# A change to a kernel

A Trainium2 kernel in raw Bass. Each change is traced through the code before it is run; then its result is given, and at the end why.

## The inputs

From the reference program:

~~~python
D_MODEL = 1024
BATCH = 1
SEQ = 128
DEPTH = 2
DEC_BATCH = 1
DEC_SEQ = 512
PAST_LEN = 128
GRID_W = 64
N_HEADS = 8
HEAD_K = 128
HEAD_V = 128
HK = N_HEADS * HEAD_K
HV = N_HEADS * HEAD_V
QKV_W = 2 * HK + HV
N_PROJ = QKV_W + HV + 4 * N_HEADS
CONV_K = 5
CHUNK = 64
POOL_WINDOWS = (2, 4, 8, 16)
N_POOL_GROUPS = 4
GC = D_MODEL // N_POOL_GROUPS
D_FF = 2816
N_EXPERTS = 8
TOP_K = 2
D_FF_E = 1408
N_DN = (DEPTH + 1) // 2
N_POOL = DEPTH // 2
N_DENSE = (DEPTH + 1) // 2
N_MOE = DEPTH // 2
ALPHA = (2.0 * DEPTH) ** 0.25
BETA_INIT = (8.0 * DEPTH) ** -0.25
EPS = 1e-6
kernel_name = 'hybrid_deltanet_pool_dit_step'
_drawn_inputs = setup_inputs
def setup_inputs(seed: int = 0) -> dict:
    key = jax.random.key(seed)
    ks = jax.random.split(key, 32)
    f32 = jnp.float32
    def nrm(k, shape, s):
        return jax.random.normal(k, shape, f32) * s
    dt = jnp.exp(jax.random.uniform(ks[12], (N_DN, 2, N_HEADS), f32, math.log(1e-3), math.log(1e-1)))
    return {
        'x_prompt': nrm(ks[0], (BATCH, SEQ, D_MODEL), 1.0),
        'x_sample': nrm(ks[1], (DEC_BATCH, DEC_SEQ, D_MODEL), 1.0),
        'state_dn': nrm(ks[2], (DEC_BATCH, N_DN, 2, N_HEADS, HEAD_K, HEAD_V), 0.1),
        'c': nrm(ks[3], (DEC_BATCH, D_MODEL), 1.0),
        'c_ctx': nrm(ks[4], (D_MODEL,), 1.0),
        'ada_w': nrm(ks[5], (DEPTH, D_MODEL, 6 * D_MODEL), 0.5 * D_MODEL ** -0.5),
        'ada_b': nrm(ks[6], (DEPTH, 6 * D_MODEL), 0.02),
        'ln_g': 1.0 + nrm(ks[7], (DEPTH, 2, D_MODEL), 0.02),
        'ln_b': nrm(ks[8], (DEPTH, 2, D_MODEL), 0.02),
        'dn_w_in': nrm(ks[9], (N_DN, D_MODEL, N_PROJ), D_MODEL ** -0.5),
        'dn_conv': nrm(ks[10], (N_DN, CONV_K, QKV_W), CONV_K ** -0.5),
        'dn_a_log': jnp.log(jax.random.uniform(ks[11], (N_DN, 2, N_HEADS), f32, 1.0, 16.0)),
        'dn_dt_bias': dt + jnp.log(-jnp.expm1(-dt)),
        'dn_norm_g': 1.0 + nrm(ks[13], (N_DN, HEAD_V), 0.02),
        'dn_w_out': nrm(ks[14], (N_DN, HV, D_MODEL), HV ** -0.5 * BETA_INIT),
        'pool_w': nrm(ks[15], (N_POOL, N_POOL_GROUPS, GC, GC), GC ** -0.5 * BETA_INIT),
        'pool_b': nrm(ks[16], (N_POOL, D_MODEL), 0.02),
        'pool_scale': 1.0 + nrm(ks[17], (N_POOL, D_MODEL), 0.02),
        'ffn_w_gu': nrm(ks[18], (N_DENSE, D_MODEL, 2 * D_FF), D_MODEL ** -0.5),
        'ffn_w_down': nrm(ks[19], (N_DENSE, D_FF, D_MODEL), D_FF ** -0.5 * BETA_INIT),
        'moe_router': nrm(ks[20], (N_MOE, D_MODEL, N_EXPERTS), D_MODEL ** -0.5),
        'moe_w_gu': nrm(ks[21], (N_MOE, N_EXPERTS, D_MODEL, 2 * D_FF_E), D_MODEL ** -0.5),
        'moe_w_down': nrm(ks[22], (N_MOE, N_EXPERTS, D_FF_E, D_MODEL), D_FF_E ** -0.5 * BETA_INIT),
    }
def setup_inputs(seed=0):
    import zlib
    import numpy as np
    out = dict(_drawn_inputs(seed))
    spreads = {}
    factors = {'state_dn': 8.0, 'dn_norm_g': 8.0, 'pool_b': 8.0, 'pool_scale': 8.0}
    for name, (base, spread) in spreads.items():
        noise = np.random.default_rng([zlib.crc32(name.encode()), seed]).standard_normal(out[name].shape)
        drawn = base * np.exp(spread * noise) if base else spread * noise
        out[name] = __import__('jax').numpy.asarray(drawn.astype(out[name].dtype))
    for name, factor in factors.items():
        out[name] = (out[name] * factor).astype(out[name].dtype)
    return out
~~~

## The kernel

This version passes the check below. Parts that the changes do not touch are left out, as marked.

~~~python
from contextlib import ExitStack
import numpy as np
import concourse.bass as bass
from concourse import mybir
F32 = mybir.dt.float32
F32R = mybir.dt.float32r
I32 = mybir.dt.int32
U32 = mybir.dt.uint32
ALU = mybir.AluOpType
ACT = mybir.ActivationFunctionType
AX = mybir.AxisListType
P = 128
D = 1024
KD = D // P
T = 5
NT = T * P
H = 8
FE = 1408
KF = FE // P
GRID_W = 64
WINDOWS = (2, 4, 8, 16)
ALPHA = (2.0 * 2) ** 0.25
EPS = 1e-6
RING = 3
LEVELS = 7
SLOTS = 18
HALVES = 4
IDENT, LT, ONES = range(3)
POOL = 3
N_CONST = POOL + 2 * len(WINDOWS)
LE, GE, GT = range(N_CONST, N_CONST + 3)
LEVEL = GT + 1
N_ALL = LEVEL + 2 * LEVELS
def shape_constants():
    r = np.arange(P)[:, None]
    c = np.arange(P)[None, :]
    m = np.zeros((P, N_ALL, P), np.float32)
    m[:, IDENT] = r == c
    m[:, LE] = r <= c
    m[:, GE] = r >= c
    m[:, LT] = r < c
    m[:, GT] = r > c
    m[:, ONES] = 1.0
    for lv in range(LEVELS):
        s = 1 << lv
        off = (r // (2 * s) == c // (2 * s)) & (r % (2 * s) >= s) & (c % (2 * s) < s)
        m[:, LEVEL + lv] = off
        m[:, LEVEL + LEVELS + lv] = off.T
    for kind, seg in enumerate((P, GRID_W)):
        for g, w in enumerate(WINDOWS):
            for t in range(P):
                base = t // seg * seg
                lo, hi = max(t - w // 2, base), min(t - w // 2 + w, base + seg)
                m[lo:hi, POOL + kind * len(WINDOWS) + g, t] = 1.0 / (hi - lo)
                m[t, POOL + kind * len(WINDOWS) + g, t] -= 1.0
    return m
class Ring:
    def __init__(self):
        self.base = 0
    def slot(self, k):
        return (self.base + k) % RING
    def loaded(self, k, i=0, per=0):
        return 32 * ((self.base + k) // RING + 1) + i * (32 * (per // RING))
    def freed(self, k, i=0, per=0):
        return 2 * (self.base + k + 1) + i * (2 * per)
def split_count(k, s, e=0):
    return 2 * k + s + 1 + 2 * RING + e * 36
def half_rows(k, s):
    return 1 if k in (14, 17) and s == 1 else 2
def backbone(nc, A, out_prompt, out_sample, out_state, mod_dram, h_dram, xs_dram, ys_dram, xpark):
    with ExitStack() as ctx:
        def sb(name, shape, dt=F32):
            return ctx.enter_context(nc.sbuf_tensor(name, shape, dt))
        def sem(name):
            return ctx.enter_context(nc.semaphore(name))
# ... lines 76 to 102 left out
        def stage():
            return ctx_all.enter_context(ExitStack())
# ... lines 105 to 109 left out
        zeros = sb("zeros", [P, D])
# ... lines 111 to 113 left out
        scratch = sb("scratch", [P, 11556])
# ... lines 115 to 137 left out
        xs_stage = x
        def carve(buf, off, n, **dims):
            ap = buf[:, off:off + n]
            if not dims:
                return ap
            names = " ".join(dims)
            return ap.rearrange(f"p ({names}) -> p {names}", **dims)
        early = xT[0:2, :, :].rearrange("p k t -> p (k t)")
        brow = early[:, 0:1536].rearrange("p (b n) -> p b n", b=3)
        mrow = early[:, 1536:3072].rearrange("p (b n) -> p b n", b=3)
        oT = carve(big, 0, H * NT, h=H, t=NT)
        vn_t = carve(big, H * NT, 3 * NT, c=3, t=NT)
        cbuf = carve(scratch, 0, 3 * 648, c=3, t=648)
        offd = carve(scratch, 0, 2 * NT, d=2, t=NT)
        cv = carve(scratch, 1944, 3 * 644, c=3, t=644)
        vt = carve(scratch, 1944, 2 * NT, d=2, t=NT)
        sq = carve(scratch, 3876, 2 * NT, d=2, t=NT)
        inv = sq
        invT = carve(scratch, 5156, 2 * NT, d=2, t=NT)
        qkT = carve(scratch, 6436, 2 * NT, d=2, t=NT)
# ... lines 158 to 161 left out
        R = gm
        rowsf = dnrows[:, :]
        ex = rowsf[:, 0:4 * NT].rearrange("p (j t) -> p j t", j=4)
        def per_tile(ap):
            return ap.rearrange("p (t c) -> p t c", t=T)
        qTk = rowsf[:, 4 * NT:6 * NT].rearrange("p (j t) -> p j t", j=2)
        modc = [modcol[:, 0, :], modcol[:, 1, :]]
        def u_all(d):
            return vt[:, d, :]
        def wT(d):
            return inv[:, d, :]
        def kdec(d):
            return ex[:, 2 * d, :]
        PP = [ctx.enter_context(nc.psum_tensor(f"pp{i}", [P, 1024], F32)) for i in range(4)]
        def bank(i):
            return PP[i // 2][:, 512 * (i % 2):512 * (i % 2) + 512]
        names = """consts_in x_in small_in cond_ps cond_ready mod_ps mod_row conv_ps conv_cols
            slot_free modcol_ps modcol_ready scp1_ready xt_ps xt_ready z_ps z_ready ab_ps gate_step
            gate_act cum_ps q_k_v_ps conv_in conv_step silu_done tok_ps sq_done v_ready ss_done rn_step
            qkn head_ps qkT_ready gram_ps gram_sb gm_ready decay_ps ex_ready a_step w_step inv_init
            off_ready vt_ps vt_sb upd_x_ps upd_y_ps inv_upd r_ready kdec_ready u_ps wt_ps u_sb wt_sb
            s_read_ps s_add_ps vn_ready o_upd s_upd sp_ready state_in state_out sqo_done sso_done
            rno_step og_step ogT_ps oT_ready res_ps res_step ln_step ln_rstd rows_in poolrows_in mrows_in
            hp_step poolT_ps poolT_sb pool_ps pool_step logit_ps route_step route_act final_out cbuf_zero
            pool_const gate_arg xs_zero slot_hi rowcount mrow1 hrow_ready h_out xs_scattered x_parked x_back hcol_ps hcol_ready rank_ps tbl_ready y_in comb_step""".split()
        S = {n: sem(n) for n in names}
        slot_loaded = [sem(f"slot_loaded{i}") for i in range(RING)]
# ... lines 189 to 191 left out
        F = [{n: sem(f"{n}{l}") for n in ("gu_ps", "sil_done", "h_done", "hT_ps", "hTh_ready", "hTl_ready",
# ... lines 193 to 195 left out
        yg_in = [sem(f"yg_in{t}") for t in range(T)]
        def cmat(m, n=0):
            buf, m = (cm, m) if m < N_CONST else (cmd, m - N_CONST)
            return buf[:, m:m + 1, :] if n else buf[:, m, :]
# ... lines 200 to 202 left out
        UNSPLIT = (ring_of[0].base, ring_of[0].base + 1)
        def hi_count(l, m, e=0):
            return (76 if l else 0) + m + 1 + e * 36
        ident = cm[:, IDENT, :]
        block = ctx.enter_context(nc.Block())
        c5 = lambda ap: ap.rearrange("p (a b) -> p a b", b=1) if False else ap
        def col_bc(ap):
            return ap.to_broadcast([P, T, P])
        def mat_bc(m):
            return cmat(m, 1).to_broadcast([P, T, P])
        AB0, SPA, SPB, G_, BETA, EG, EK, EL, BG, TMP, NA, T2 = range(12)
        def gcol(which, d, hd):
            return gates5[:, which, :, bass.ds(hd + 8 * d, 1)]
        LN_STEPS = 8
        ROUTE_SEL = 23
        @block.sync
        def _(sp):
# ... lines 220 to 224 left out
            sp.dma_start(convr[:, :], A["dn_conv"][0].rearrange("j (c p) -> (j c) p", p=P)).then_inc(S["small_in"], 16)
            def fill(k, parts, i=0, per=0, l=None):
                if l is None:
                    sp.wait_ge(S["slot_free"], ring.freed(k, i, per))
                else:
                    sp.wait_ge(slot_split[l], 2 * (k + 1) + i * (2 * per))
                for dst, src in parts(ring.slot(k)):
                    sp.dma_start(dst, src).then_inc(slot_loaded[ring.slot(k)], 16)
            def cols512(w, k0, nk, c0):
                wv = w.rearrange("(k p) n -> p k n", p=P)
                a = (nk + 1) // 2
                def parts(s):
                    return [(wring[:, s, 0:a, :], wv[:, k0:k0 + a, bass.ds(c0, 512)]),
                            (wring[:, s, a:nk, :], wv[:, k0 + a:k0 + nk, bass.ds(c0, 512)])]
                return parts
# ... lines 240 to 258 left out
                    def parts(s, c=c):
                        dst = wring[:, s, 0:2, :].rearrange("p a (b n) -> p (a b) n", n=P)
                        return [(dst[:, 4 * a:4 * a + 4, :], w_in[:, 4 * a:4 * a + 4, bass.ds(hd * P + D * c, P)])
                                for a in range(2)]
# ... lines 263 to 272 left out
                        def parts(s, j=j, w=w, a=a):
                            return [(wring[:, s, 0:4, w * u:w * u + w],
                                     gv[:, 4 * a:4 * a + 4, bass.ds(up_off[u] + 256 * j, w)]) for u in range(2)]
# ... lines 276 to 282 left out
            def read_ahead(l, w):
                for k in range(2):
                    sp.wait_ge(slot_split[l], 2 * (k + 1) + 36 * (8 if l else 2))
                    for dst, src in cols512(w, 4 * k, 4, 0)(ring.slot(k)):
                        sp.dma_start(dst, src).then_inc(slot_loaded[ring.slot(k)], 16)
                ring.base += 2
            def park(l):
                sp.wait_ge(S["slot_free"], 2 * UNSPLIT[l] + 2 * RING)
                sp.wait_ge(S["hrow_ready"], 2 * T * (1 + 2 * l))
                if l == 0:
                    sp.dma_start(h_dram.rearrange("(t p) d -> p t d", p=P), hrow[:, :, :]).then_inc(S["h_out"], 16)
                sp.dma_start(xpark.rearrange("(t p) d -> p t d", p=P), x[:, :, :]).then_inc(S["x_parked"], 16)
            def unpark(l):
                f = F[l]
                if l == 0:
                    last = 30
                else:
                    last = sp.value_load(tbl[0:1, 1, 9:10], min_val=9, max_val=SLOTS) * 2
                sp.wait_ge(f["xsT_ps"], last)
                sp.wait_ge(S["x_parked"], 16 * (l + 1))
                sp.dma_start(x[:, :, :], xpark.rearrange("(t p) d -> p t d", p=P)).then_inc(S["x_back"], 16)
# ... lines 304 to 310 left out
            def parts(s):
                dst = wring[:, s, :, :].rearrange("p a (b n) -> p (a b) n", n=256)
                return [(dst[:, 4 * a:4 * a + 4, :], wp[:, 4 * a:4 * a + 4, :]) for a in range(2)]
# ... lines 314 to 329 left out
        def _(pe):
            ring = Ring()
            pe.sem_inc(S["slot_free"], 2 * RING)
            def slot(k, i=0, per=0):
                pe.wait_ge(slot_loaded[ring.slot(k)], ring.loaded(k, i, per))
                return ring.slot(k)
            def gemm5(k, nk, lhs, c0, first, last, done, i=0, per=0, n=512, free=None):
                s = slot(k, i, per)
                for t in range(T):
                    if first and free is not None:
                        free(t)
                    for kk_ in range(nk):
                        mm = pe.matmul(bank(t)[:, 0:n], lhs(c0 + kk_, t), wring[:, s, kk_, 0:n],
                                       start=(first and kk_ == 0), stop=(last and kk_ == nk - 1))
                    if last:
                        mm.then_inc(done, 1)
                if not last:
                    mm.then_inc(S["slot_free"], 2)
# ... lines 348 to 373 left out
            def transpose_x():
                pe.wait_ge(S["x_in"], 32)
                for t in range(T):
                    if t >= 4:
                        pe.wait_ge(S["xt_ready"], 2 * (t - 3))
                    for k in range(KD):
                        mm = pe.transpose(PP[t % 4][:, k * P:(k + 1) * P], x[:, t, k * P:(k + 1) * P], ident)
                    mm.then_inc(S["xt_ps"], 1)
            pe.wait_ge(S["modcol_ready"], 2)
            transpose_x()
            def lhs_x(k, t):
                return xT[:, k, t * P:(t + 1) * P]
            def lhs_o(k, t):
                return oT[:, k, t * P:(t + 1) * P]
# ... lines 388 to 408 left out
            def tiles(j):
                return slice(j * P, (j + 1) * P)
            def mm5(dst, lhs, rhs, sig, n):
                for t in range(T):
                    mm = pe.matmul(dst[:, tiles(t)], lhs(t), rhs(t), start=True, stop=True)
                mm.then_inc(S[sig], 1)
            with pe.Fori(0, H) as hd:
# ... lines 416 to 426 left out
                for c in range(3):
                    pe.wait_ge(S["silu_done"], hd * 3 + (c + 1))
                    for t in range(T):
                        o = 0 if t == 0 else 132 + (t - 1) * P
                        mm = pe.transpose(PP[c][:, tiles(t)], cv[:, c, o:o + P], ident)
                    mm.then_inc(S["tok_ps"], 1)
                for c in range(2):
                    pe.wait_ge(S["qkn"], hd * 2 + (c + 1))
# ... lines 435 to 445 left out
                    if j >= 2:
                        pe.wait_ge(S["gram_sb"], hd * 2 + (j - 1))
                    pe.matmul(PP[j][:, 0:512], cmat(m), gm[:, j, 0:512], start=True, stop=True)
                    pe.matmul(PP[j][:, 512:NT], cmat(m), gm[:, j, 512:NT], start=True, stop=True)\
                        .then_inc(S["decay_ps"], 1)
                def vt_level(n):
                    d = n % 2
                    pe.wait_ge(S["off_ready"], hd * 14 + (n + 1))
                    if n < 2:
                        pe.wait_ge(S["inv_init"], hd * 4 + 4)
                        pe.wait_ge(S["ex_ready"], hd * 4 + 4)
                    else:
                        pe.wait_ge(S["inv_upd"], hd * 28 + 2 * (n - 1))
                    mm5(PP[d], lambda t: offd[:, d, tiles(t)], lambda t: invT[:, d, tiles(t)], "vt_ps", 1)
                def xy_level(n):
                    d = n % 2
                    pe.wait_ge(S["vt_sb"], hd * 14 + (n + 1))
                    mm5(PP[d], lambda t: inv[:, d, tiles(t)], lambda t: vt[:, d, tiles(t)], "upd_x_ps", 1)
                    mm5(PP[2 + d], lambda t: vt[:, d, tiles(t)], lambda t: inv[:, d, tiles(t)], "upd_y_ps", 1)
                for lv in range(LEVELS):
                    for d in range(2):
                        vt_level(2 * lv + d)
                    for d in range(2):
                        xy_level(2 * lv + d)
                for d in range(2):
                    pe.wait_ge(S["inv_upd"], hd * 28 + (26 + 2 * d))
                    pe.wait_ge(S["r_ready"], hd * 4 + 4)
                    mm5(PP[d], lambda t: invT[:, d, tiles(t)], lambda t: R[:, d, tiles(t)], "u_ps", 1)
                    mm5(PP[2 + d], lambda t: R[:, 2 + d, tiles(t)], lambda t: invT[:, d, tiles(t)], "wt_ps", 1)
                pe.wait_ge(S["u_sb"], hd * 2 + 2)
                pe.wait_ge(S["wt_sb"], hd * 2 + 2)
                pe.wait_ge(S["kdec_ready"], hd * 2 + 2)
                for k in range(T):
                    for d in range(2):
# ... lines 480 to 513 left out
                def xs_group(i, t, g, b):
                    pe.wait_ge(f["xTl_ready"], 2 * (i + t) + (g + 1))
                    for k in range(4):
                        mm = pe.transpose(bank(b)[:, k * P:(k + 1) * P],
                                          xs_stage[:, t, (4 * g + k) * P:(4 * g + k + 1) * P], ident)
                    mm.then_inc(f["xsT_ps"], 1)
                def h_group(q, j, t):
                    pe.wait_ge(f["h_done"], q + 1)
                    pe.wait_ge(f["hTl_ready"], q + 1)
                    for c in range(2 if j < 5 else 1):
                        mm = pe.transpose(bank(7)[:, c * P:(c + 1) * P], hbuf[:, t, c * P:(c + 1) * P], ident)
                    mm.then_inc(f["hT_ps"], 1)
                def nest(n, body, t=0):
                    body(t)
                    if t + 1 < T:
                        if isinstance(n, int):
                            nest(n, body, t + 1)
                        else:
                            with pe.If(n > t + 1):
                                nest(n, body, t + 1)
# ... lines 534 to 656 left out
        def _(pool):
# ... lines 658 to 661 left out
            def load_rows(n, layer, which, ln):
                for r in range(2):
                    pool.dma_start(rows[:, r, :], mod_dram[layer, r, which * D:(which + 1) * D].partition_broadcast(P))\
                        .then_inc(S["rows_in"], 16)
                pool.dma_start(rows[:, 2, :], A["ln_g"][layer, ln].partition_broadcast(P)).then_inc(S["rows_in"], 16)
                pool.dma_start(rows[:, 3, :], A["ln_b"][layer, ln].partition_broadcast(P)).then_inc(S["rows_in"], 16)
            def load_mod_rows(layer, sub):
                for r in range(2):
                    for i in range(2):
                        w = 3 * sub + 1 - i
                        pool.dma_start(mrows[:, 2 * i + r, :], mod_dram[layer, r, w * D:(w + 1) * D].partition_broadcast(P))\
                            .then_inc(S["mrows_in"], 16)
            def low_halves(l):
                ring_p = ring_of[l]
                def low(k, s, e=0, per=0):
                    nk = half_rows(k, s)
                    w = 256 if k in (10, 11) else 512
                    hs = (2 * k + s) % HALVES
                    pool.wait_ge(S["slot_hi"], hi_count(l, 2 * k + s, e))
                    pool.tensor_tensor(wlo[:, hs, 0:nk, 0:w], wring[:, ring_p.slot(k), 2 * s:2 * s + nk, 0:w],
                                       whi[:, hs, 0:nk, 0:w].bitcast(F32), ALU.subtract).then_inc(slot_split[l], 1)
# ... lines 683 to 691 left out
            def rstds(n):
                for t in range(T):
                    m = n * T + t
                    pool.wait_ge(S["ln_step"], (m * LN_STEPS) + 3)
                    pool.tensor_scalar(rstd[:, 0, t:t + 1], lnmv[:, t, 1:2], EPS, None, ALU.add).then_inc(S["ln_rstd"], 1)
                    pool.wait_ge(S["ln_rstd"], 2 * m + 1)
                    pool.tensor_tensor(rstd[:, 1, t:t + 1], rstd[:, 0, t:t + 1], mhalf[:, 0:1], ALU.pow).then_inc(S["ln_rstd"], 1)
# ... lines 699 to 706 left out
            zrow = zeros[:, :].rearrange("p (o d) -> p o d", o=1)
            pool.dma_start(xs_dram.rearrange("(t p) d -> p t d", p=P), zrow.to_broadcast([P, SLOTS, D])).then_inc(S["xs_zero"], 16)
            pool.dma_start(ys_dram.rearrange("(t p) d -> p t d", p=P)[:, 2 * T:, :], zrow.to_broadcast([P, SLOTS - 2 * T, D]))\
                .then_inc(S["xs_zero"], 16)
            with pool.Fori(0, H) as hd:
                pool.wait_ge(S["oT_ready"], hd + 1)
# ... lines 713 to 717 left out
                    pool.wait_ge(S["ss_done"], hd * 4 + 2 * (c + 1))
                    pool.tensor_tensor(ss[:, 4 + c, :], ss[:, 2 + c, :], mhalf[:, :], ALU.pow).then_inc(S["rn_step"], 1)
                for d in range(2):
                    for dst in (inv, invT):
                        pool.tensor_tensor(per_tile(dst[:, d, :]), mat_bc(IDENT), mat_bc(ONES), ALU.mult)\
                            .then_inc(S["inv_init"], 1)
                for n in range(2 * LEVELS):
                    lv, d = n // 2, n % 2
                    pool.wait_ge(S["a_step"], hd * 4 + (2 * d + 2))
                    if n < 2:
                        pool.wait_ge(S["conv_step"], hd * 15 + 15)
                    else:
                        pool.wait_ge(S["vt_ps"], hd * 14 + (n - 1))
                    pool.tensor_tensor(per_tile(offd[:, d, :]), per_tile(ex[:, 2 * d, :]),
                                       mat_bc(LEVEL + LEVELS * d + lv), ALU.mult).then_inc(S["off_ready"], 1)
                pool.wait_ge(S["decay_ps"], hd * 4 + 4)
                pool.wait_ge(S["v_ready"], hd + 1)
                for d in range(2):
                    pool.tensor_tensor(per_tile(R[:, d, :]), per_tile(vn_t[:, 2, :]), col_bc(gcol(BETA, d, hd)), ALU.mult)\
                        .then_inc(S["r_ready"], 1)
                for d in range(2):
                    pool.tensor_tensor(per_tile(R[:, 2 + d, :]), per_tile(vn_t[:, 1, :]), col_bc(gcol(BG, d, hd)), ALU.mult)\
                        .then_inc(S["r_ready"], 1)
                for d in range(2):
                    pool.wait_ge(S["off_ready"], hd * 14 + 14)
                    pool.tensor_tensor(per_tile(kdec(d)), per_tile(vn_t[:, 1, :]), col_bc(gcol(EK, d, hd)), ALU.mult)\
                        .then_inc(S["kdec_ready"], 1)
                pool.wait_ge(S["sso_done"], hd * 2 + 2)
                pool.tensor_tensor(ss[:, 7, :], ss[:, 6, :], mhalf[:, :], ALU.pow).then_inc(S["rno_step"], 1)
            pool.wait_ge(S["oT_ready"], H + 1)
            pool.wait_ge(S["state_out"], 32 * H + 1)
            load_rows(0, 0, 2, 0)
            load_mod_rows(0, 1)
            rstds(0)
            pool.wait_ge(S["h_out"], 16)
            pool.wait_ge(S["x_parked"], 16)
# ... lines 754 to 785 left out
            load_rows(2, 1, 2, 0)
            pool.wait_ge(S["hrow_ready"], 4 * T)
            load_mod_rows(1, 1)
            rstds(2)
            pool.wait_ge(S["tbl_ready"], 1)
            pool.wait_ge(S["hrow_ready"], 6 * T)
            pool.wait_ge(S["xs_zero"], 32)
            for t in range(T):
                for i in range(2):
                    pool.indirect_dma_start(xs_dram[:, :], bass.IndirectOffsetOnAxis(ap=pos[:, i, t:t + 1].bitcast(U32), axis=0),
                                            hrow[:, t, :], None).then_inc(S["xs_scattered"], 16)
            pool.wait_ge(S["xs_scattered"], 160)
            pool.wait_ge(S["x_parked"], 32)
# ... lines 799 to 803 left out
        def _(act):
# ... lines 805 to 836 left out
            act.activation(gates5[:, EG:EG + 3, :, :].rearrange("p s t h -> p s (t h)"), cum, ACT.Exp).then_inc(S["gate_act"], 1)
            with act.Fori(0, H) as hd:
                act.wait_ge(S["oT_ready"], hd + 1)
                for d in range(2):
                    act.dma_start(state[:, d, :], A["state_dn"][0, 0, d, bass.ds(hd, 1)].rearrange("a k v -> (a k) v"))\
                        .then_inc(S["state_in"], 16)
                act.wait_ge(S["cbuf_zero"], hd + 1)
                for c in range(3):
                    act.wait_ge(S["q_k_v_ps"], hd * 3 + (c + 1))
                    act.activation(cbuf[:, c, 2:130], PP[c][:, 0:P], ACT.Copy)
                    act.activation(cbuf[:, c, 134:646], PP[c][:, P:NT], ACT.Copy).then_inc(S["conv_in"], 1)
                for c in range(3):
                    act.wait_ge(S["conv_step"], hd * 15 + 5 * (c + 1))
                    act.activation(cv[:, c, :], cv[:, c, :], ACT.Silu).then_inc(S["silu_done"], 1)
                for c in range(2):
                    act.wait_ge(S["tok_ps"], hd * 3 + (c + 1))
                    act.activation(sq[:, c, :], PP[c][:, 0:NT], ACT.Square).then_inc(S["sq_done"], 1)
                act.wait_ge(S["tok_ps"], hd * 3 + 3)
                act.activation(vn_t[:, 2, :], PP[2][:, 0:NT], ACT.Copy).then_inc(S["v_ready"], 1)
                for c in range(2):
                    act.wait_ge(S["head_ps"], hd * 2 + (c + 1))
                    act.activation(qTk[:, c, :], PP[c][:, 0:NT], ACT.Copy).then_inc(S["qkT_ready"], 1)
                for c, dst in enumerate((kk, qk)):
                    act.wait_ge(S["gram_ps"], hd * 2 + (c + 1))
                    act.activation(dst, PP[2 + c][:, 0:NT], ACT.Copy).then_inc(S["gram_sb"], 1)
                for j in range(4):
                    act.wait_ge(S["decay_ps"], hd * 4 + (j + 1))
                    act.activation(ex[:, j, :], PP[j][:, 0:NT], ACT.Exp).then_inc(S["ex_ready"], 1)
                for n in range(2 * LEVELS):
                    d = n % 2
                    act.wait_ge(S["vt_ps"], hd * 14 + (n + 1))
                    act.activation(vt[:, d, :], PP[d][:, 0:NT], ACT.Copy).then_inc(S["vt_sb"], 1)
                for d in range(2):
                    act.wait_ge(S["u_ps"], hd * 2 + (d + 1))
                    act.activation(u_all(d), PP[d][:, 0:NT], ACT.Copy).then_inc(S["u_sb"], 1)
                    act.wait_ge(S["wt_ps"], hd * 2 + (d + 1))
                    act.activation(wT(d), PP[2 + d][:, 0:NT], ACT.Copy).then_inc(S["wt_sb"], 1)
                for d in range(2):
                    act.wait_ge(S["s_add_ps"], hd * 10 + (d + 1))
                    act.wait_ge(S["state_out"], hd * 32 + 1)
                    act.activation(state_new[:, d, :], bank(4 * d + 2)[:, 0:P], ACT.Copy).then_inc(S["sp_ready"], 1)
                for d in range(2):
                    act.wait_ge(S["sp_ready"], hd * 2 + (d + 1))
                    act.dma_start(out_state[0, 0, d, bass.ds(hd, 1)].rearrange("a k v -> (a k) v"), state_new[:, d, :])\
                        .then_inc(S["state_out"], 16)
                act.wait_ge(S["o_upd"], hd * 19 + 19)
                act.activation(invT[:, 0, :], oacc, ACT.Square).then_inc(S["sqo_done"], 1)
                act.wait_ge(S["ogT_ps"], hd + 1)
                act.activation(oT[:, bass.ds(hd, 1), :].rearrange("p a t -> p (a t)"), PP[0][:, 0:NT], ACT.Copy)\
                    .then_inc(S["oT_ready"], 1)
            act.wait_ge(S["state_out"], 32 * H + 1)
            def slot_row(tile):
                return tile.with_bounds(min_val=0, max_val=SLOTS - 1) * P
            def ffn(l):
                f = F[l]
                def load_tokens(n, c):
                    with act.Fori(0, n) as t:
                        src = xs_dram[bass.ds(slot_row(c + t), P), :] if l else h_dram[bass.ds(t * P, P), :]
                        act.dma_start(xs_stage[:, bass.ds(t, 1), :].rearrange("p a d -> p (a d)"), src)\
                            .then_inc(f["xs_in"], 16)
                def xs_high(i, t, g, b):
                    act.wait_ge(f["xsT_ps"], 2 * (i + t) + (g + 1))
                    act.activation(xTh[:, 4 * g:4 * g + 4, t * P:(t + 1) * P],
                                   bank(b).rearrange("p (k t) -> p k t", k=4), ACT.Copy).then_inc(f["xTh_ready"], 1)
                def h_high(q0, n, j):
                    nk = 2 if j < 5 else 1
                    with act.Fori(0, n) as t:
                        act.wait_ge(f["hT_ps"], q0 + t + 1)
                        act.activation(hTh[:, 2 * j:2 * j + nk, bass.ds(t * P, P)],
                                       bank(7)[:, 0:nk * P].rearrange("p (k t) -> p k t", k=nk), ACT.Copy)\
                            .then_inc(f["hTh_ready"], 1)
                def silus(q0, n, j):
                    w = 256 if j < 5 else 128
                    for t in range(T):
                        b = t if j % 2 == 0 or t > 1 else 5 + t
                        def one(t=t, b=b):
                            act.wait_ge(f["gu_ps"], q0 + (t + 1))
                            act.activation(hbuf[:, t, 0:w], bank(b)[:, 0:w], ACT.Silu).then_inc(f["sil_done"], 1)
                        if t == 0 or l == 0:
                            one()
                        else:
                            with act.If(n > t):
                                one()
# ... lines 920 to 922 left out
                        def one(t=t, b=b):
                            act.wait_ge(f["down_ps"], c * 2 + n * a + (t + 1))
                            act.wait_ge(f["y_out"], (c * 2 + n * a) * 16 + 1)
                            act.activation(ybuf[:, t, :], bank(b), ACT.Copy).then_inc(f["y_copied"], 1)
                            act.wait_ge(f["y_copied"], c * 2 + n * a + (t + 2))
                            act.dma_start(ys_dram[bass.ds(slot_row(c + t), P), 512 * a:512 * a + 512], ybuf[:, t, :])\
                                .then_inc(f["y_out"], 16)
# ... lines 930 to 987 left out
        def _(dve):
# ... lines 989 to 1024 left out
            def gstep(ins):
                step[0] += 1
                ins.then_inc(S["gate_step"], 1)
                dve.wait_ge(S["gate_step"], step[0])
# ... lines 1029 to 1045 left out
            with dve.Fori(0, H) as hd:
                dve.wait_ge(S["oT_ready"], hd + 1)
                for c in range(3):
                    dve.wait_ge(S["conv_in"], hd * 3 + (c + 1))
                    for j in range(5):
# ... lines 1051 to 1053 left out
                        else:
                            dve.wait_ge(S["conv_step"], hd * 15 + (5 * c + j))
                            ins = dve.scalar_tensor_tensor(cv[:, c, :], cbuf[:, c, j:j + 644], wcol, cv[:, c, :],
                                                           ALU.mult, ALU.add)
                        ins.then_inc(S["conv_step"], 1)
                for c in range(2):
                    dve.wait_ge(S["sq_done"], hd * 2 + (c + 1))
                    dve.tensor_reduce(ss[:, c, :], per_tile(sq[:, c, :]), AX.X, ALU.add).then_inc(S["ss_done"], 1)
                    dve.wait_ge(S["ss_done"], hd * 4 + (2 * c + 1))
                    dve.tensor_scalar(ss[:, 2 + c, :], ss[:, c, :], EPS, float(P) if c == 0 else 1.0, ALU.add, ALU.mult)\
# ... lines 1064 to 1070 left out
                for d in range(2):
                    dve.wait_ge(S["ex_ready"], hd * 4 + (2 * d + 1))
                    a = ex[:, 2 * d, :]
                    dve.tensor_tensor(a, a, kk, ALU.mult).then_inc(S["a_step"], 1)
                    dve.wait_ge(S["a_step"], hd * 4 + (2 * d + 1))
                    dve.tensor_tensor(per_tile(a), per_tile(a), col_bc(gcol(BETA, d, hd)), ALU.mult).then_inc(S["a_step"], 1)
                for d in range(2):
                    dve.wait_ge(S["ex_ready"], hd * 4 + (2 * d + 2))
                    w = ex[:, 2 * d + 1, :]
                    dve.tensor_tensor(w, w, qk, ALU.mult).then_inc(S["w_step"], 1)
                    dve.wait_ge(S["w_step"], hd * 4 + (2 * d + 1))
                    dve.tensor_tensor(per_tile(qkT[:, d, :]), per_tile(w), mat_bc(GE if d else LE), ALU.mult)\
                        .then_inc(S["w_step"], 1)
                dve.wait_ge(S["a_step"], hd * 4 + 4)
                dve.memset(oacc, 0.0).then_inc(S["o_upd"], 1)
                for n in range(2 * LEVELS):
                    d = n % 2
                    dve.wait_ge(S["upd_x_ps"], hd * 14 + (n + 1))
                    if n < 2:
                        dve.wait_ge(S["inv_init"], hd * 4 + 4)
                    else:
                        dve.wait_ge(S["inv_upd"], hd * 28 + 2 * (n - 1))
                    dve.tensor_tensor(invT[:, d, :], invT[:, d, :], PP[d][:, 0:NT], ALU.subtract).then_inc(S["inv_upd"], 1)
                    dve.wait_ge(S["upd_y_ps"], hd * 14 + (n + 1))
                    dve.tensor_tensor(inv[:, d, :], inv[:, d, :], PP[2 + d][:, 0:NT], ALU.subtract).then_inc(S["inv_upd"], 1)
                n_o = 1
                for k in range(T):
                    for d in range(2):
                        t = k if d == 0 or k == 0 else T - k
                        tt = slice(t * P, (t + 1) * P)
                        if k:
                            dve.wait_ge(S["s_read_ps"], hd * 8 + (2 * (k - 1) + d + 1))
                            dve.wait_ge(S["u_sb"], hd * 2 + 2)
                            dve.tensor_tensor(vnew[:, d, :], u_all(d)[:, tt], bank(4 * d)[:, 0:P], ALU.subtract)\
                                .then_inc(S["vn_ready"], 1)
# ... lines 1106 to 1126 left out
                dve.wait_ge(S["sqo_done"], hd + 1)
                dve.tensor_reduce(ss[:, 6, :], per_tile(invT[:, 0, :]), AX.X, ALU.add).then_inc(S["sso_done"], 1)
                dve.wait_ge(S["sso_done"], hd * 2 + 1)
                dve.tensor_scalar(ss[:, 6, :], ss[:, 6, :], 1.0 / P, EPS, ALU.mult, ALU.add).then_inc(S["sso_done"], 1)
# ... lines 1131 to 1134 left out
                dve.tensor_tensor(per_tile(og), per_tile(og),
                                  ngb[:, :].rearrange("p (o c) -> p o c", o=1).to_broadcast([P, T, P]), ALU.mult)\
                    .then_inc(S["og_step"], 1)
                dve.wait_ge(S["og_step"], hd * 3 + 2)
                dve.tensor_tensor(per_tile(og), per_tile(og), acc[:, :, bass.ds(hd * P, P)], ALU.mult)\
                    .then_inc(S["og_step"], 1)
                dve.wait_ge(S["off_ready"], hd * 14 + 14)
                dve.wait_ge(S["vt_ps"], hd * 14 + 14)
                dve.memset(cbuf, 0.0).then_inc(S["cbuf_zero"], 1)
            def layer_norm(n):
                for t in range(T):
                    base = (n * T + t) * LN_STEPS
                    xt = x[:, t, :]
                    ready(n, t)
                    for a in range(2):
                        dve.bn_stats(lnst[:, t, a, :], x[:, t, 512 * a:512 * a + 512]).then_inc(S["ln_step"], 1)
                    dve.wait_ge(S["ln_step"], base + 2)
                    dve.bn_aggr(lnmv[:, t, :], lnst[:, t, :, :].rearrange("p a b -> p (a b)")).then_inc(S["ln_step"], 1)
                    dve.wait_ge(S["ln_step"], base + 3)
                    dve.wait_ge(S["ln_rstd"], 2 * (n * T + t) + 2)
                    dve.tensor_scalar(xt, xt, lnmv[:, t, 0:1], rstd[:, 1, t:t + 1], ALU.subtract, ALU.mult)\
                        .then_inc(S["ln_step"], 1)
                    dve.wait_ge(S["ln_step"], base + 4)
                    dve.tensor_tensor(xt, xt, rows[:, 2, :], ALU.mult).then_inc(S["ln_step"], 1)
                    dve.wait_ge(S["ln_step"], base + 5)
                    dve.tensor_tensor(xt, xt, rows[:, 3, :], ALU.add).then_inc(S["ln_step"], LN_STEPS - 5)
            res_n = [0]
            def ready(n, t):
                dve.wait_ge(S["res_step"], res_after[n])
            res_after = {}
            def rstep(ins):
                res_n[0] += 1
                ins.then_inc(S["res_step"], 1)
                return res_n[0]
# ... lines 1169 to 1179 left out
            def rwait(ins):
                dve.wait_ge(S["res_step"], rstep(ins))
# ... lines 1182 to 1199 left out
                def high(k, s, e=0, per=0):
                    nk = half_rows(k, s)
                    w = 256 if k in (10, 11) else 512
                    hs = (2 * k + s) % HALVES
                    if s == 0:
                        dve.wait_ge(slot_loaded[ring_v.slot(k)], ring_v.loaded(k, e, per))
                    dve.tensor_copy(whi[:, hs, 0:nk, 0:w], wring[:, ring_v.slot(k), 2 * s:2 * s + nk, 0:w])\
                        .then_inc(S["slot_hi"], 1)
# ... lines 1208 to 1229 left out
                def xs_low(i, t, g, b):
                    dve.wait_ge(f["xTh_ready"], 2 * (i + t) + (g + 2))
                    dst = (slice(None), slice(4 * g, 4 * g + 4), slice(t * P, (t + 1) * P))
                    dve.tensor_tensor(xTl[dst], bank(b).rearrange("p (k t) -> p k t", k=4), xTh[dst].bitcast(F32),
                                      ALU.subtract).then_inc(f["xTl_ready"], 1)
                def h_low(q0, n, j):
                    nk = 2 if j < 5 else 1
                    with dve.Fori(0, n) as t:
                        dve.wait_ge(f["hTh_ready"], q0 + t + 2)
                        dve.tensor_tensor(hTl[:, 2 * j:2 * j + nk, bass.ds(t * P, P)],
                                          bank(7)[:, 0:nk * P].rearrange("p (k t) -> p k t", k=nk),
                                          hTh[:, 2 * j:2 * j + nk, bass.ds(t * P, P)].bitcast(F32), ALU.subtract)\
                            .then_inc(f["hTl_ready"], 1)
# ... lines 1243 to 1246 left out
                        def one(t=t, b=b):
                            dve.wait_ge(f["sil_done"], q0 + (t + 1))
                            dve.tensor_tensor(hbuf[:, t, 0:w], hbuf[:, t, 0:w], bank(b)[:, w:2 * w], ALU.mult)\
                                .then_inc(f["h_done"], 1)
# ... lines 1251 to 1330 left out
            def rts(ins):
                step[0] += 1
                ins.then_inc(S["route_step"], 1)
                dve.wait_ge(S["route_step"], step[0])
# ... lines 1335 to 1392 left out
_INS = ["x_prompt", "x_sample", "state_dn", "c", "c_ctx", "ada_w", "ada_b", "ln_g", "ln_b", "dn_w_in", "dn_conv",
        "dn_a_log", "dn_dt_bias", "dn_norm_g", "dn_w_out", "pool_w", "pool_b", "pool_scale", "ffn_w_gu",
        "ffn_w_down", "moe_router", "moe_w_gu", "moe_w_down"]
def kernel(**inputs):
# ... lines 1397 to 1401 left out
    for name in _INS:
        arrays[f"in_{name}"] = _np.ascontiguousarray(inputs[name])
        A[name] = nc.dram_tensor(f"in_{name}", arrays[f"in_{name}"].shape, F32, kind="ExternalInput").ap()
    arrays["in_consts"] = shape_constants()
    A["consts"] = nc.dram_tensor("in_consts", arrays["in_consts"].shape, F32, kind="ExternalInput").ap()
    outs = [nc.dram_tensor(n, s, F32, kind="ExternalOutput").ap()
            for n, s in (("y_prompt", (1, P, D)), ("y_sample", (1, 4 * P, D)), ("new_state", (1, 1, 2, H, P, P)))]
    scratch = [nc.dram_tensor(n, s, F32, kind="Internal").ap()
# ... lines 1410 to 1415 left out
~~~

## The check

Each version is built for the chip and then run in the instruction-level simulator with its race detector on. The run must end, and the outputs must be finite and agree with the reference within bounds. A version can fail by a data race, a semaphore race, a deadlock, NaN or inf, wrong values, a read of memory that it has not written, or a refusal by the build. The simulator fills memory that was never written with NaN and refuses most reads of bytes that still belong to an earlier tile. The race detector takes semaphore waits and drains, with what follows from them, as order. Queue order serves between TensorE's matmuls and transposes, except in the row-tile case below; on another engine it does not order a compute instruction's write after an earlier compute instruction's read, whatever the distance. It also counts as data races, when nothing orders them, two engines on one PSUM bank and 32-partition quadrant, reads included; two matmuls from different row tiles of one tiling mode into one bank and quadrant; and two Pool instructions in which different Q7 cores both read or both write the same 16 partitions, the cores being counted from each operand's start partition. A wait on an engine's compute instruction covers its earlier compute instructions. Most reads of SBUF or PSUM bytes last written under another tensor's name are refused, padding included.

## Change 1, to the kernel above

~~~diff
--- before.py
+++ after.py
@@ -30,7 +30,7 @@
 N_CONST = POOL + 2 * len(WINDOWS)
 LE, GE, GT = range(N_CONST, N_CONST + 3)
 LEVEL = GT + 1
-N_ALL = LEVEL + 2 * LEVELS
+N_ALL = LEVEL + LEVELS
 def shape_constants():
     r = np.arange(P)[:, None]
     c = np.arange(P)[None, :]
@@ -43,9 +43,10 @@
     m[:, ONES] = 1.0
     for lv in range(LEVELS):
         s = 1 << lv
-        off = (r // (2 * s) == c // (2 * s)) & (r % (2 * s) >= s) & (c % (2 * s) < s)
-        m[:, LEVEL + lv] = off
-        m[:, LEVEL + LEVELS + lv] = off.T
+        i = np.arange(P // 2)[None, :]
+        same = r // (2 * s) == i // s
+        m[:, LEVEL + lv, :P // 2] = -1.0 * (same & (r % (2 * s) < s))
+        m[:, LEVEL + lv, P // 2:] = -1.0 * (same & (r % (2 * s) >= s))
     for kind, seg in enumerate((P, GRID_W)):
         for g, w in enumerate(WINDOWS):
             for t in range(P):
@@ -148,7 +149,6 @@
         oT = carve(big, 0, H * NT, h=H, t=NT)
         vn_t = carve(big, H * NT, 3 * NT, c=3, t=NT)
         cbuf = carve(scratch, 0, 3 * 648, c=3, t=648)
-        offd = carve(scratch, 0, 2 * NT, d=2, t=NT)
         cv = carve(scratch, 1944, 3 * 644, c=3, t=644)
         vt = carve(scratch, 1944, 2 * NT, d=2, t=NT)
         sq = carve(scratch, 3876, 2 * NT, d=2, t=NT)
@@ -179,7 +179,7 @@
             slot_free modcol_ps modcol_ready scp1_ready xt_ps xt_ready z_ps z_ready ab_ps gate_step
             gate_act cum_ps q_k_v_ps conv_in conv_step silu_done tok_ps sq_done v_ready ss_done rn_step
             qkn head_ps qkT_ready gram_ps gram_sb gm_ready decay_ps ex_ready a_step w_step inv_init
-            off_ready vt_ps vt_sb upd_x_ps upd_y_ps inv_upd r_ready kdec_ready u_ps wt_ps u_sb wt_sb
+            vt_zero vt_ps vt_sb upd_x_ps upd_y_ps inv_upd r_ready kdec_ready u_ps wt_ps u_sb wt_sb
             s_read_ps s_add_ps vn_ready o_upd s_upd sp_ready state_in state_out sqo_done sso_done
             rno_step og_step ogT_ps oT_ready res_ps res_step ln_step ln_rstd rows_in poolrows_in mrows_in
             hp_step poolT_ps poolT_sb pool_ps pool_step logit_ps route_step route_act final_out cbuf_zero
@@ -210,6 +210,16 @@
             return ap.to_broadcast([P, T, P])
         def mat_bc(m):
             return cmat(m, 1).to_broadcast([P, T, P])
+        def half_of(buf, d, lv, h, t=None):
+            s = 1 << lv
+            if t is None:
+                return buf[:, d, :].rearrange("p (t b h s) -> p t b h s", t=T, h=2, s=s)[:, :, :, h, :]
+            return buf[:, d, t * P:(t + 1) * P].rearrange("p (b h s) -> p b h s", h=2, s=s)[:, :, h, :]
+        def half_ps(b, t, lv):
+            s = 1 << lv
+            if t is None:
+                return bank(b)[:, 0:T * 64].rearrange("p (t b s) -> p t b s", t=T, s=s)
+            return bank(b)[:, 64 * t:64 * t + 64].rearrange("p (b s) -> p b s", s=s)
         AB0, SPA, SPB, G_, BETA, EG, EK, EL, BG, TMP, NA, T2 = range(12)
         def gcol(which, d, hd):
             return gates5[:, which, :, bass.ds(hd + 8 * d, 1)]
@@ -449,26 +459,37 @@
                     pe.matmul(PP[j][:, 512:NT], cmat(m), gm[:, j, 512:NT], start=True, stop=True)\
                         .then_inc(S["decay_ps"], 1)
                 def vt_level(n):
-                    d = n % 2
-                    pe.wait_ge(S["off_ready"], hd * 14 + (n + 1))
+                    lv, d = n // 2, n % 2
                     if n < 2:
                         pe.wait_ge(S["inv_init"], hd * 4 + 4)
                         pe.wait_ge(S["ex_ready"], hd * 4 + 4)
+                        pe.wait_ge(S["a_step"], hd * 4 + 4)
                     else:
-                        pe.wait_ge(S["inv_upd"], hd * 28 + 2 * (n - 1))
-                    mm5(PP[d], lambda t: offd[:, d, tiles(t)], lambda t: invT[:, d, tiles(t)], "vt_ps", 1)
+                        pe.wait_ge(S["inv_upd"], hd * 26 + 2 * (n - 1))
+                    for t in range(T):
+                        mm = pe.matmul(half_ps(2 * d, t, lv), ex[:, 2 * d, tiles(t)], half_of(invT, d, lv, 1 - d, t),
+                                       start=True, stop=True)
+                    mm.then_inc(S["vt_ps"], 1)
                 def xy_level(n):
-                    d = n % 2
+                    lv, d = n // 2, n % 2
                     pe.wait_ge(S["vt_sb"], hd * 14 + (n + 1))
-                    mm5(PP[d], lambda t: inv[:, d, tiles(t)], lambda t: vt[:, d, tiles(t)], "upd_x_ps", 1)
-                    mm5(PP[2 + d], lambda t: vt[:, d, tiles(t)], lambda t: inv[:, d, tiles(t)], "upd_y_ps", 1)
+                    for t in range(T):
+                        mm = pe.matmul(half_ps(2 * d, t, lv), inv[:, d, tiles(t)], half_of(vt, d, lv, 1 - d, t),
+                                       start=True, stop=True)
+                    mm.then_inc(S["upd_x_ps"], 1)
+                    if lv < LEVELS - 1:
+                        pe.wait_ge(S["vt_zero"], hd * 12 + (n + 1))
+                        for t in range(T):
+                            mm = pe.matmul(half_ps(4 + 2 * d, t, lv), vt[:, d, tiles(t)], half_of(inv, d, lv, d, t),
+                                           start=True, stop=True)
+                        mm.then_inc(S["upd_y_ps"], 1)
                 for lv in range(LEVELS):
                     for d in range(2):
                         vt_level(2 * lv + d)
                     for d in range(2):
                         xy_level(2 * lv + d)
                 for d in range(2):
-                    pe.wait_ge(S["inv_upd"], hd * 28 + (26 + 2 * d))
+                    pe.wait_ge(S["inv_upd"], hd * 26 + (25 + d))
                     pe.wait_ge(S["r_ready"], hd * 4 + 4)
                     mm5(PP[d], lambda t: invT[:, d, tiles(t)], lambda t: R[:, d, tiles(t)], "u_ps", 1)
                     mm5(PP[2 + d], lambda t: R[:, 2 + d, tiles(t)], lambda t: invT[:, d, tiles(t)], "wt_ps", 1)
@@ -721,15 +742,14 @@
                     for dst in (inv, invT):
                         pool.tensor_tensor(per_tile(dst[:, d, :]), mat_bc(IDENT), mat_bc(ONES), ALU.mult)\
                             .then_inc(S["inv_init"], 1)
-                for n in range(2 * LEVELS):
+                for n in range(2 * (LEVELS - 1)):
                     lv, d = n // 2, n % 2
-                    pool.wait_ge(S["a_step"], hd * 4 + (2 * d + 2))
                     if n < 2:
-                        pool.wait_ge(S["conv_step"], hd * 15 + 15)
+                        pool.wait_ge(S["tok_ps"], hd * 3 + 3)
                     else:
-                        pool.wait_ge(S["vt_ps"], hd * 14 + (n - 1))
-                    pool.tensor_tensor(per_tile(offd[:, d, :]), per_tile(ex[:, 2 * d, :]),
-                                       mat_bc(LEVEL + LEVELS * d + lv), ALU.mult).then_inc(S["off_ready"], 1)
+                        pool.wait_ge(S["upd_y_ps"], hd * 12 + (n - 1))
+                    z = zeros[:, 0:T * 64].rearrange("p (t b s) -> p t b s", t=T, s=1 << lv)
+                    pool.tensor_tensor(half_of(vt, d, lv, d), z, z, ALU.mult).then_inc(S["vt_zero"], 1)
                 pool.wait_ge(S["decay_ps"], hd * 4 + 4)
                 pool.wait_ge(S["v_ready"], hd + 1)
                 for d in range(2):
@@ -739,11 +759,12 @@
                     pool.tensor_tensor(per_tile(R[:, 2 + d, :]), per_tile(vn_t[:, 1, :]), col_bc(gcol(BG, d, hd)), ALU.mult)\
                         .then_inc(S["r_ready"], 1)
                 for d in range(2):
-                    pool.wait_ge(S["off_ready"], hd * 14 + 14)
+                    pool.wait_ge(S["vt_ps"], hd * 14 + 14)
                     pool.tensor_tensor(per_tile(kdec(d)), per_tile(vn_t[:, 1, :]), col_bc(gcol(EK, d, hd)), ALU.mult)\
                         .then_inc(S["kdec_ready"], 1)
                 pool.wait_ge(S["sso_done"], hd * 2 + 2)
                 pool.tensor_tensor(ss[:, 7, :], ss[:, 6, :], mhalf[:, :], ALU.pow).then_inc(S["rno_step"], 1)
+            pool.wait_ge(S["xs_zero"], 32)
             pool.wait_ge(S["oT_ready"], H + 1)
             pool.wait_ge(S["state_out"], 32 * H + 1)
             load_rows(0, 0, 2, 0)
@@ -789,7 +810,6 @@
             rstds(2)
             pool.wait_ge(S["tbl_ready"], 1)
             pool.wait_ge(S["hrow_ready"], 6 * T)
-            pool.wait_ge(S["xs_zero"], 32)
             for t in range(T):
                 for i in range(2):
                     pool.indirect_dma_start(xs_dram[:, :], bass.IndirectOffsetOnAxis(ap=pos[:, i, t:t + 1].bitcast(U32), axis=0),
@@ -840,7 +860,7 @@
                 for d in range(2):
                     act.dma_start(state[:, d, :], A["state_dn"][0, 0, d, bass.ds(hd, 1)].rearrange("a k v -> (a k) v"))\
                         .then_inc(S["state_in"], 16)
-                act.wait_ge(S["cbuf_zero"], hd + 1)
+                act.wait_ge(S["cbuf_zero"], 1)
                 for c in range(3):
                     act.wait_ge(S["q_k_v_ps"], hd * 3 + (c + 1))
                     act.activation(cbuf[:, c, 2:130], PP[c][:, 0:P], ACT.Copy)
@@ -862,10 +882,6 @@
                 for j in range(4):
                     act.wait_ge(S["decay_ps"], hd * 4 + (j + 1))
                     act.activation(ex[:, j, :], PP[j][:, 0:NT], ACT.Exp).then_inc(S["ex_ready"], 1)
-                for n in range(2 * LEVELS):
-                    d = n % 2
-                    act.wait_ge(S["vt_ps"], hd * 14 + (n + 1))
-                    act.activation(vt[:, d, :], PP[d][:, 0:NT], ACT.Copy).then_inc(S["vt_sb"], 1)
                 for d in range(2):
                     act.wait_ge(S["u_ps"], hd * 2 + (d + 1))
                     act.activation(u_all(d), PP[d][:, 0:NT], ACT.Copy).then_inc(S["u_sb"], 1)
@@ -1083,16 +1099,31 @@
                         .then_inc(S["w_step"], 1)
                 dve.wait_ge(S["a_step"], hd * 4 + 4)
                 dve.memset(oacc, 0.0).then_inc(S["o_upd"], 1)
-                for n in range(2 * LEVELS):
-                    d = n % 2
-                    dve.wait_ge(S["upd_x_ps"], hd * 14 + (n + 1))
+                def mask_v(n):
+                    lv, d = n // 2, n % 2
+                    m = cmat(LEVEL + lv, 1)[:, :, 64 * d:64 * d + 64].rearrange("p o (b s) -> p o b s", s=1 << lv)
+                    dve.wait_ge(S["vt_ps"], hd * 14 + (n + 1))
                     if n < 2:
-                        dve.wait_ge(S["inv_init"], hd * 4 + 4)
-                    else:
-                        dve.wait_ge(S["inv_upd"], hd * 28 + 2 * (n - 1))
-                    dve.tensor_tensor(invT[:, d, :], invT[:, d, :], PP[d][:, 0:NT], ALU.subtract).then_inc(S["inv_upd"], 1)
-                    dve.wait_ge(S["upd_y_ps"], hd * 14 + (n + 1))
-                    dve.tensor_tensor(inv[:, d, :], inv[:, d, :], PP[2 + d][:, 0:NT], ALU.subtract).then_inc(S["inv_upd"], 1)
+                        dve.wait_ge(S["tok_ps"], hd * 3 + 3)
+                    dve.tensor_tensor(half_of(vt, d, lv, 1 - d), half_ps(2 * d, None, lv),
+                                      m.to_broadcast([P, T, 64 >> lv, 1 << lv]), ALU.mult).then_inc(S["vt_sb"], 1)
+                def update(n):
+                    lv, d = n // 2, n % 2
+                    for psum, dst, b, h in (("upd_x_ps", invT, 2 * d, 1 - d), ("upd_y_ps", inv, 4 + 2 * d, d)):
+                        if lv == LEVELS - 1 and dst is inv:
+                            continue
+                        dve.wait_ge(S[psum], hd * (14 if dst is invT else 12) + (n + 1))
+                        if n < 2:
+                            dve.wait_ge(S["inv_init"], hd * 4 + 4)
+                        else:
+                            dve.wait_ge(S["inv_upd"], hd * 26 + 2 * (n - 1))
+                        cols = half_of(dst, d, lv, h)
+                        dve.tensor_tensor(cols, cols, half_ps(b, None, lv), ALU.add).then_inc(S["inv_upd"], 1)
+                for lv in range(LEVELS):
+                    for d in range(2):
+                        mask_v(2 * lv + d)
+                    for d in range(2):
+                        update(2 * lv + d)
                 n_o = 1
                 for k in range(T):
                     for d in range(2):
@@ -1138,9 +1169,6 @@
                 dve.wait_ge(S["og_step"], hd * 3 + 2)
                 dve.tensor_tensor(per_tile(og), per_tile(og), acc[:, :, bass.ds(hd * P, P)], ALU.mult)\
                     .then_inc(S["og_step"], 1)
-                dve.wait_ge(S["off_ready"], hd * 14 + 14)
-                dve.wait_ge(S["vt_ps"], hd * 14 + 14)
-                dve.memset(cbuf, 0.0).then_inc(S["cbuf_zero"], 1)
             def layer_norm(n):
                 for t in range(T):
                     base = (n * T + t) * LN_STEPS
~~~

### Trace

1. Hunks in order.
   - `N_ALL` is 14+7=21 instead of 28. Each level has one matrix holding two 64-column row masks valued -1.
   - `offd` (scratch 0..1280, over `cbuf`) goes; semaphore `off_ready` becomes `vt_zero`.
   - New views: `half_of` on `vt`/`inv`/`invT`, `half_ps` on `bank(b)` columns 0..320.
   - PE: `vt_level` and `xy_level` work on half columns in banks 0/2 and 4/6. `inv_upd` is 26 per head and `upd_y_ps` 12.
   - Pool: `offd` products become zeroing of half of `vt`; `kdec` waits on `vt_ps`; the `xs_zero` wait moves earlier.
   - ACT: `cbuf_zero` is awaited at 1; the `vt` copies go.
   - DVE: `mask_v` and `update` replace the subtract loop; the per-head `cbuf` memset goes.

2. Does the algebra hold? For d=0 the old `offd[k,m]` kept k in the second s-half and m in the first half of the same 2s block. `invT` is block diagonal in s blocks, so the product lived in columns h=1, rows h=0. New: the full `ex.T` times `half_of(invT, d, lv, 1 - d, t)` gives columns h=1, and the mask keeps rows with `r // (2 * s) == i // s` and `r % (2 * s) < s`, where i//s is the 2s-block number b. For d=1 the halves swap and columns 64..128 keep rows h=1. Both match. The mask is -1, so ADD replaces SUBTRACT. The x update touches columns 1-d. The y update, `vt.T @ inv`, has nonzero m only in half d, so its columns are h=d, as coded.

3. Is unmasked `ex` harmful? The other triangle is now multiplied by exact zeros of `invT`, or lands in rows that the mask zeroes. An inf there would have made NaN under the old 0-mask product too, so values are finite.

4. Does `vt` hold old values when read whole as the stationary operand of `upd_y`? Half 1-d is written by `mask_v(n)` and half d by Pool's `half_of(vt, d, lv, d)`. PE waits for `vt_sb` n+1 and `vt_zero` `hd * 12 + (n + 1)`. At level 6 only half 1-d is read by `upd_x`, and `mask_v(12)`/`mask_v(13)` write it. Every byte read is written.

5. Orders on `vt`.
   - Pool zero n=2 waits `upd_y_ps` hd*12+1, the finish of y(0), which covers the earlier x(0) and follows `mask_v(0)` through `vt_sb`.
   - `mask_v(2)` writes bytes zeroed at n=0; DVE's `update(0)` already waited for `upd_y_ps` 1, behind `vt_zero` 1.
   - Middle, n=7: Pool waits 6, which is y(5). Last, n=11: Pool waits 10, which is y(9).
   - Zeroing and masking of the same n touch disjoint halves.
   - The first write over `cv` (1944..3876) waits `tok_ps` hd*3+3, after all transposes of `cv`, which follow Silu. Both Pool and DVE hold that wait.
   - ACT's later `u_all` write follows `u_ps`, behind all `vt` matmuls and their waits.

6. `inv_upd` counts. Levels 0..5 give 4 each, 24; level 6 gives 2; total 26. `vt_level(2)` waits 2, after both updates of n=0; n=13 waits 24, after n=11. The final PE waits are 25 and 26, after `update(12)` and `update(13)`. `mm5` into `PP[0]` reuses bank 0 after update(12) read it, and `PP[1]` bank 2 after update(13). Banks 4 and 6 were last read by updates 10 and 11, covered. The in-place updates wait on 2(n-1) of their own semaphore, and on `upd_x_ps`/`upd_y_ps`, so PE reads of the columns are finished.

7. PSUM overlap. `upd_x` overwrites bank 2d only after `vt_sb`, the end of DVE's read. While DVE adds x from bank 0, PE can write y into bank 4 or work in bank 2 or 6. The next vt in bank 0 waits for both updates. At n<2, `ex_ready` hd*4+4 ends ACT's reads of all four `PP`. ACT's PSUM copies resume only after `u_ps`; `PP[0]` then holds banks 0 and 1 while DVE may read bank 2. No bank is shared. The five start matmuls in one bank use disjoint 64-column ranges and none accumulates, so the Trainium skill's rule that `first_mm` clears the bank's bits, not its data, leaves the values intact.

8. Removed waits. `a_step` moved from Pool to PE (`hd * 4 + 4`), so `ex` is final when read. `kdec` overwrites `ex[:, 2d]` after `vt_ps` hd*14+14, the last read. The `conv_step` wait served `offd` over `cbuf`, now gone.

9. Can `cbuf` keep its zero borders? ACT writes 2..130 and 134..646; the gaps stay from the first memset, whose count of 1 the old hd=0 wait already required. With `offd` gone, does another buffer overlap? Lines 158 to 161 are left out. `qkT` ends at 7716, and 11556-7716=3840 is just `gm` 4·640 plus `kk` and `qk`. `oacc` is zeroed right behind an `a_step` wait, which fits reuse of `kk`. `og` cannot lie in `cbuf`, since the old memset followed it without waiting for `ogT_ps`. An overlay by `oacc` is not fully excluded but unlikely. Next-head ACT writes to `cbuf` follow DVE's reads through `conv_step` 15, which Silu awaited.

10. Legality. `half_of` with all tiles is [P,5,64/s,s], three free dims. The mask broadcasts [P,1,64/s,s] to the same shape; at lv=0 it is [P,5,64,1] and at lv=6 [P,5,1,64]. DVE takes one PSUM input per instruction, as the Trainium skill requires. Pool touches SBUF only. Matmul output and moving shapes agree, 64 columns each, 320 fp32 in a 512 bank. `cmd` is already read by DVE through `GE`/`LE`; its size line is left out.

11. `zeros` is a DMA source before the head loop, so it is filled by then in lines left out; Pool only reads it. The earlier `xs_zero` wait needs 32 from DMAs issued before the loop, so nothing new blocks. Cycle check: Pool zero(0) needs only `tok_ps`, PE vt(0) needs `a_step` and `inv_init`, DVE needs `vt_ps`, and each level unlocks the next.

12. No fault follows from the printed lines. The riskiest new access is Pool's zeroing of `vt` among DVE writes and PE reads, closed by `pool.wait_ge(S["upd_y_ps"], hd * 12 + (n - 1))` and PE's `vt_zero` wait. The remaining doubt is left-out aliases of `cbuf` and `zeros`. The forecast is a pass.

Verdict before the run: it passes the check (chance of passing: 84 in 100).

### Result

The version passed the check.

## Why change 1 passed

A near version failed with a semaphore race:

~~~text
SemaphoreRace: PE (I-1560) waits for semaphore $141 vt_zero >= 11, which can be met by Pool (I-6001) (incremented it to 11) and also by Pool (I-6006) (incremented it to 14): on hardware the wait may pass after either.
~~~

From that version to this one:

~~~diff
--- before.py
+++ after.py
@@ -479,5 +479,5 @@
                     mm.then_inc(S["upd_x_ps"], 1)
                     if lv < LEVELS - 1:
-                        pe.wait_ge(S["vt_zero"], hd * 14 + (n + 1))
+                        pe.wait_ge(S["vt_zero"], hd * 12 + (n + 1))
                         for t in range(T):
                             mm = pe.matmul(half_ps(4 + 2 * d, t, lv), vt[:, d, tiles(t)], half_of(inv, d, lv, d, t),
@@ -751,5 +751,4 @@
                     z = zeros[:, 0:T * 64].rearrange("p (t b s) -> p t b s", t=T, s=1 << lv)
                     pool.tensor_tensor(half_of(vt, d, lv, d), z, z, ALU.mult).then_inc(S["vt_zero"], 1)
-                pool.sem_inc(S["vt_zero"], 2)
                 pool.wait_ge(S["decay_ps"], hd * 4 + 4)
                 pool.wait_ge(S["v_ready"], hd + 1)
~~~

The place most easily broken is the hand-over of `vt` between three engines, counted by `vt_zero`. PE's `upd_y` matmuls read all of `vt[:, d, tiles(t)]`; half 1-d comes from `mask_v`, half d from Pool's zeroing. Pool loops over `2 * (LEVELS - 1)` = 12 values of n, so one head adds 12, and PE waits for `hd * 12 + (n + 1)`. From n=2 on, Pool's zeroing n waits for `upd_y_ps` at `hd * 12 + (n - 1)`, so Pool is held back by the very matmuls that wait on it. An increment that a PE wait does not count comes after that wait or after the increments that it counts.

The near version made the total 14 with `pool.sem_inc(S["vt_zero"], 2)` after the loop and had PE wait for `hd * 14 + (n + 1)`. The message shows the result: the wait for `vt_zero >= 11` (n=10 of head 0) can be met by Pool I-6001, which brings it to 11, and by I-6006, which brings it to 14. An increment of 2 ending at 14 is that `sem_inc`; it carries no wait of its own and no tensor instruction's completion. That it may be counted ahead of the zeroings is the message's "on hardware the wait may pass after either". Without it, only zeroings move the semaphore. The rule comes from the message.

The trace in hindsight. The forecast was right. Steps 4, 5 and 6 decided it: the two waits before `upd_y`, Pool's `upd_y_ps` wait, and the counts 12 and 26, which recount correctly (6 levels of 4, plus 2).

In step 9 "the gaps stay from the first memset, whose count of 1 the old hd=0 wait already required" is right, and "since the old memset followed it without waiting for `ogT_ps`" is borne out by the printed lines, which have no such wait between the last `og` product and `dve.memset(cbuf, 0.0)`. The same step's "`gm` 4·640 plus `kk` and `qk`" guesses at left-out lines 158 to 161. Step 11 takes the fill of `zeros` from left-out lines.

The pass settles, for the simulator, the open doubts over what overlays `cbuf` and whether `zeros` is filled.

To carry over. When a loop that feeds a semaphore gets fewer trips than its neighbours, give its waits its own per-iteration total, and do not pad the count with a bare `sem_inc` behind compute instructions on the same queue, unless a wait or an explicit drain orders it after them, or a wait orders it after the waits that do not count it.
